# A change to a kernel

A Trainium2 kernel in raw Bass. Each change is traced through the code before it is run; then its result is given, and at the end why.

## The inputs

From the reference program:

~~~python
D_MODEL = 2048
BATCH = 1
SEQ = 256
DEPTH = 1
DEC_BATCH = 8
DEC_SEQ = 4
PAST_LEN = 2048
PAGE_SIZE = 128
MIX_WIDTH = D_MODEL
MLSTM_WIDTH = MIX_WIDTH // 2
MLSTM_HEADS = 4
MLSTM_HEAD_DIM = MLSTM_WIDTH // MLSTM_HEADS
MLSTM_CHUNK = 64
SSM_WIDTH = MIX_WIDTH - MLSTM_WIDTH
SSM_GROUP = 16
SSM_GROUPS = SSM_WIDTH // SSM_GROUP
SSM_STATE = 64
PLE_DIM = 256
PEER_HEADS = 8
PEER_KEYS = 128
PEER_EXPERTS = PEER_KEYS * PEER_KEYS
PEER_TOPK = 16
PEER_KEY_DIM = 128
PEER_BLOCK = 128
EPS = 1e-6
OFF_Q = 0
OFF_K = OFF_Q + MLSTM_WIDTH
OFF_V = OFF_K + MLSTM_WIDTH
OFF_O = OFF_V + MLSTM_WIDTH
OFF_I = OFF_O + MLSTM_WIDTH
OFF_F = OFF_I + MLSTM_HEADS
OFF_U = OFF_F + MLSTM_HEADS
IN_COLS = OFF_U + SSM_WIDTH
kernel_name = 'hymba_mlstm_s5_peer_decode_step'
~~~

The reference program's inputs, by name, type and shape:

~~~text
x_prompt: float32 [1, 256, 2048]
x_sample: float32 [8, 4, 2048]
state_mlstm_C: float32 [1, 8, 4, 256, 256]
state_mlstm_n: float32 [1, 8, 4, 256]
state_mlstm_m: float32 [1, 8, 4]
state_ssm_re: float32 [1, 8, 64, 64]
state_ssm_im: float32 [1, 8, 64, 64]
p_prompt: float32 [1, 1, 256, 256]
p_sample: float32 [1, 8, 4, 256]
norm_mix: float32 [1, 2048]
w_in: float32 [1, 2048, 5128]
b_igate: float32 [1, 4]
b_fgate: float32 [1, 4]
mlstm_norm: float32 [1, 1024]
ssm_A_re: float32 [1, 64, 64]
ssm_A_im: float32 [1, 64, 64]
ssm_B_re: float32 [1, 64, 64, 16]
ssm_B_im: float32 [1, 64, 64, 16]
ssm_C_re: float32 [1, 64, 16, 64]
ssm_C_im: float32 [1, 64, 16, 64]
ssm_D: float32 [1, 64, 16]
ssm_log_dt: float32 [1, 64]
w_glu: float32 [1, 1024, 1024]
b_glu: float32 [1, 1024]
w_out: float32 [1, 2048, 2048]
norm_ffn: float32 [1, 2048]
peer_w_q: float32 [1, 2048, 1024]
peer_keys: float32 [1, 8, 2, 128, 64]
peer_u: float32 [1, 16384, 2048]
peer_v: float32 [1, 16384, 2048]
norm_ple: float32 [1, 2048]
w_ple_gate: float32 [1, 2048, 2048]
w_ple_proj: float32 [1, 256, 2048]
norm_final: float32 [2048]
~~~

## The kernel

This version passes the check below. Parts that the changes do not touch are left out, as marked.

~~~python
from contextlib import ExitStack
import math
# ... lines 3 to 8 stand in the diff
AX = mybir.AxisListType
P = 128
D = 2048
KD = D // P
TP, NB, NS = 256, 8, 4
TS = NB * NS
T = TP + TS
TOK = [(0, 128), (128, 128), (256, TS)]
H, DH = 4, 256
MW = H * DH
G, SP_, GC = 64, 64, 16
NJ = G * SP_ // P
CH = 16
NCH = TP // CH
PH, PK, TK = 8, 128, 16
PLE = 256
EPS = 1e-6
WB = 256
# ... lines 27 to 29 left out
O_Z = 2 * NJ * T
O_U = O_Z + 32 * T
O_MIX = O_U + 8 * T
O_EX = O_MIX + 16 * T
# ... lines 34 to 42 stand in the diff
    def do(self, ins, sem=None):
        s = self.chain if sem is None else sem
        ins.then_inc(s, 1)
        self.n[s.name] = self.n.get(s.name, 0) + 1
        self.open[s.name] = s
    def settle(self):
        for name, s in self.open.items():
            n = self.n[name]
            if self.per is not None:
                i, per = self.per
                self.eng.wait_ge(s, i * per.get(name, 0) + n)
            else:
                self.eng.wait_ge(s, n)
        self.open = {}
    def loop(self, i, per):
        self.per, self.at = (i, per), dict(self.n)
    def leave(self, trips):
        per = self.per[1]
        for name, n in self.n.items():
            assert n - self.at.get(name, 0) == per.get(name, 0), (name, n - self.at.get(name, 0))
            self.n[name] = self.at.get(name, 0) + trips * per.get(name, 0)
        self.per = None
def build(nc, ins, outs):
# ... lines 66 to 79 stand in the diff
        ones = sb("ones", [P, P])
        iota = sb("iota", [P, P])
        gv = sb("gv", [P, 88])
        rstd = sb("rstd", [P, T])
        rs = sb("rs", [P, T])
        gel = sb("gel", [P, 2, T])
# ... lines 86 to 90 left out
        par = ex3[:, 0, 200:208]
# ... lines 92 to 97 stand in the diff
            if len(shape) == 2:
                ap = ap.rearrange("p (a b) -> p a b", b=shape[1])
            elif len(shape) == 3:
                ap = ap.rearrange("p (a b c) -> p a b c", b=shape[1], c=shape[2])
            return ap
# ... lines 103 to 105 left out
        zT = wk(O_Z, 32, T)
        uT = wk(O_U, 8, T)
        mix = wk(O_MIX, 16, T)
# ... lines 109 to 125 left out
        ds = bass.ds
# ... lines 127 to 135 left out
        def pe_linear(pe, name, rhs):
            base, nb, kt = STREAM[name]
            def blk(i, s, first):
                pe.wait_ge(sem(f"w_in{s}"), 16 * (base // 2 + 1) + i * 16)
                for c in range(2):
                    if not first:
                        pe.wait_ge(sem("mm_freed"), i * 4 + (2 * base + 2 * s + c - 3))
                    for k in range(kt):
                        m = pe.matmul(ps[2 * s + c][:, 0:T],
                                      ring[:, s, k * WB + c * P:k * WB + (c + 1) * P], rhs[:, k, :],
                                      start=(k == 0), stop=(k == kt - 1))
                    m.then_inc(sem("mm_done"), 1)
            i0 = 0
            if base == 0:
                blk(0, 0, True)
                blk(0, 1, True)
                i0 = 1
            with pe.Fori(i0, nb // 2) as i:
                blk(i, 0, False)
                blk(i, 1, False)
        def act_norm(act, n):
            for q in range(4):
                o_act.do(act.activation(nT[:, 4 * q:4 * q + 4, :], hT[:, 4 * q:4 * q + 4, :], ACT.Square),
# ... lines 159 to 172 stand in the diff
            o.settle()
            o.do(v.tensor_tensor(t, r, r, ALU.mult))
            o.settle()
            o.do(v.scalar_tensor_tensor(t, t, -0.5, x, ALU.mult, ALU.mult))
# ... lines 177 to 182 stand in the diff
            Ar, Ai, dre, th, mag, sn, sh, k, c, t, are, aim, fre, fim = R[:14]
# ... lines 184 to 325 left out
        CR = [wk(4096 * i, NB, 2, DH) for i in range(2)]
# ... lines 327 to 342 left out
        hb, hsq = r4[:, 0:2, :], r4[:, 2:4, :]
# ... lines 344 to 402 left out
            pe.wait_ge(sem("mm_freed"), 2 * (STREAM["glu"][0] + 4))
# ... lines 404 to 493 left out
        def act_mlstm(act, o):
# ... lines 495 to 507 left out
            for g in range(12):
                arr, rest = divmod(g, 6)
                i, half = divmod(rest, 2)
# ... lines 511 to 519 left out
            for h in range(H):
# ... lines 521 to 530 left out
                o.do(act.activation(hsq, hb, ACT.Square), sem("hsq_done"))
                act.wait_ge(sem("hms_ready"), h + 1)
# ... lines 533 to 538 stand in the diff
            v.wait_ge(sem("ml_in"), 32)
# ... lines 540 to 554 left out
            first = r4[:, :, TP:T:NS]
# ... lines 556 to 577 left out
            for i in range(3):
                for h in range(H):
                    n = TOK[i][1]
                    a = ktok[0:n, i, h * DH:(h + 1) * DH]
# ... lines 582 to 587 stand in the diff
                if h >= 2:
                    v.wait_ge(sem("num_done"), 2 * (h - 1))
                for i, (lo, hi, t0) in enumerate(((0, 256, 0), (256, 384, 128), (384, 416, TP))):
                    n = TOK[i][1]
                    o.do(v.tensor_scalar(S[0:n, lo:hi], r5[0:n, h, t0:t0 + hi - lo], cols[0:n, 4 * i + h:4 * i + h + 1],
                                         0.0, ALU.subtract, ALU.max), sem("sarg_ready") if i == 2 else None)
# ... lines 594 to 623 left out
                for b in range(NB):
                    v.wait_ge(sem("cn_done"), NB * h + b + 1)
                    cs = CR[h % 2][:, b].rearrange("p a b -> p (a b)")
# ... lines 627 to 631 left out
                o.do(v.tensor_tensor(ncol[:, 1:9, h, :], ntmp, ps[5][:, 2:18].rearrange("p (a b) -> p a b", b=2),
                                     ALU.add), sem("nc_read"))
                v.wait_ge(sem("hss_done"), h + 1)
                o.do(v.tensor_scalar(rs[:], ps[1][:, 0:T], 1.0 / DH, EPS, ALU.mult, ALU.add), sem("hms_ready"))
                v.wait_ge(sem("hsd_ready"), h + 1)
                newton(v, o, rstd[:], rs[:], r7[:, 0, :])
                for e in range(2):
                    o.do(v.scalar_tensor_tensor(hb[:, e, :], hb[:, e, :], gv[:, 64 + 2 * h + e:65 + 2 * h + e], rstd[:],
                                                ALU.mult, ALU.mult))
# ... lines 641 to 648 stand in the diff
        scr = wk(4352, 3, 16 * PK)
        tv = wk(10496, 16, TK)
        ti = work[:, 10752:11008].bitcast(U32).rearrange("p (a b) -> p a b", b=TK)
# ... lines 652 to 660 left out
# ... lines 661 to 708 stand in the diff
# ... lines 709 to 731 left out
            with pe.Fori(1, NP_) as i:
# ... lines 733 to 800 stand in the diff
                    act.wait_ge(sem("scr_done"), 4 * i + b + 1)
                    dst = scr[0:n, i, :].rearrange("p (h c k) -> p h c k", c=2, k=PK)[:, 4 * (b // 2):4 * (b // 2) + 4, b % 2, :]
                    o.do(act.copy(dst, ps[b][0:n, 0:512].rearrange("p (h k) -> p h k", k=PK)), sem("scr_copied"))
# ... lines 804 to 809 left out
            for q in range(3):
                o.do(act.copy(ex3[:, q, :], ps[4 + q][:, 0:T]), sem("ex3_copied"))
            with act.Fori(0, NP_) as i:
                o.loop(i, {"g_copied": 2})
                for s in range(2):
                    act.wait_ge(sem("g_done"), i * 2 + (s + 1))
# ... lines 816 to 851 stand in the diff
                o.settle()
                def best16(src, m, val, idx):
                    for half in range(2):
# ... lines 855 to 903 left out
            with v.Fori(1, NP_) as i:
                o.loop(i, {"oh_ready": 2, "dve_own": 14})
                for s in range(2):
                    onehots(i, s, False)
# ... lines 908 to 942 stand in the diff
# ... lines 943 to 946 left out
# ... lines 947 to 965 stand in the diff
# ... lines 966 to 968 left out
        def pe_tail(pe):
            pe.wait_ge(sem("p_in"), 48)
            pe.wait_ge(sem("pv_added"), 16)
            for i, (t0, n) in enumerate(TOK):
                for c in range(2):
                    m = pe.transpose(ps[c][:, t0:t0 + n], pN[0:n, i, c * P:(c + 1) * P], ident[0:n, 0:n])
            m.then_inc(sem("pt_done"), 1)
            pe_norm(pe, 2)
# ... lines 977 to 992 stand in the diff
                        pe.wait_ge(sem("e_copied"), c - 1)
# ... lines 994 to 996 left out
# ... lines 997 to 1005 stand in the diff
# ... lines 1006 to 1009 left out
                for j in range(4):
# ... lines 1011 to 1037 stand in the diff
                i, q = divmod(g, 4)
                n = TOK[i][1]
# ... lines 1040 to 1057 stand in the diff
                n = TOK[i][1]
# ... lines 1059 to 1062 left out
        def _(sp):
            for i, (t0, n) in enumerate(TOK):
                src = ins["x_prompt"][0, t0:t0 + n, :] if i < 2 else ins["x_sample"].rearrange("b s d -> (b s) d")
                sp.dma_start(xin[0:n, i, :], src).then_inc(sem(f"x_in{i}"), 16)
            v = sem("vec_in")
            at = 0
# ... lines 1069 to 1076 left out
            def weights(name, src, c0):
                base, nb, kt = STREAM[name]
                w = src.rearrange("(k p) n -> p k n", p=P)
                first = 0
                if base == 0:
                    for s in range(2):
                        sp.dma_start(ring[:, s, 0:kt * WB].rearrange("p (k n) -> p k n", n=WB),
                                     w[:, :, c0 + s * WB:c0 + (s + 1) * WB]).then_inc(sem(f"w_in{s}"), 16)
                    first = 1
                with sp.Fori(first, nb // 2) as i:
                    for s in range(2):
                        sp.wait_ge(sem("mm_done"), i * 4 + 2 * (base + s) - 2)
                        sp.dma_start(ring[:, s, 0:kt * WB].rearrange("p (k n) -> p k n", n=WB),
                                     w[:, :, ds(i * (2 * WB) + (c0 + s * WB), WB)]).then_inc(sem(f"w_in{s}"), 16)
            w_in = ins["w_in"][0]
            s5 = sem("s5_in")
            for q, name in enumerate(AB):
                sp.dma_start(r32[0:NJ, q, :], ins[name][0].rearrange("(j g) p -> j (g p)", g=2)).then_inc(s5, 16)
            sp.dma_start(dtr[0:NJ, :], ins["ssm_log_dt"][0].rearrange("(j g) -> j g", g=2)).then_inc(s5, 16)
            for q, name in enumerate(("re", "im")):
                sp.dma_start(Bn[q], ins[f"ssm_B_{name}"][0].rearrange("(j g) p c -> (g p) j c", g=2)).then_inc(s5, 16)
                sp.dma_start(Cn[q], ins[f"ssm_C_{name}"][0].rearrange("(u r) c p -> (r c) u p", r=8)).then_inc(s5, 16)
# ... lines 1099 to 1102 left out
            weights("u", w_in, 4 * MW + 8)
# ... lines 1104 to 1111 stand in the diff
        def _(pool):
# ... lines 1113 to 1141 left out
        def _(pe):
# ... lines 1143 to 1157 left out
            pe.wait_ge(sem("n_ready"), KD)
# ... lines 1159 to 1177 left out
            for g in range(8):
                src, q, half = [Bbd, Cbd][g // 4], (g // 2) % 2, g % 2
# ... lines 1180 to 1191 left out
            pe.wait_ge(sem("mm_freed"), 8)
# ... lines 1193 to 1220 left out
            pe_linear(pe, "glu", uT)
# ... lines 1222 to 1231 stand in the diff
        def _(act):
            o_act.eng = act
# ... lines 1234 to 1247 left out
            def copy_tiles(name, dst, fn=None):
                base, nb, kt = STREAM[name]
                def one(i, b, peeled=False):
                    act.wait_ge(sem("mm_done"), i * 4 + (2 * base + b + 1))
                    src = ps[b][:, 0:T]
                    d = dst[:, b, :] if peeled else dst[:, ds(i * 4 + b, 1), :]
                    if not peeled:
                        src = src.unsqueeze(1)
                    o.do(act.copy(d, src), sem("mm_freed"))
# ... lines 1257 to 1269 left out
            for g in range(8):
                dst = [BT, CT][g // 4][(g // 2) % 2]
                half = g % 2
# ... lines 1273 to 1285 left out
            o.do(act.copy(sout[:, 2:6, :], ps[7][:, 0:512].rearrange("p (a b) -> p a b", b=P)), sem("sout_ready"))
            o.do(act.activation(zT[:, 24:32, :], zT[:, 24:32, :], ACT.Sigmoid), sem("og_ready"))
            base = STREAM["glu"][0]
            for c in range(8):
                act.wait_ge(sem("mm_done"), 2 * base + c + 1)
                if c >= 2:
                    act.wait_ge(sem("glu_ready"), c - 1)
# ... lines 1293 to 1300 stand in the diff
        def _(v):
# ... lines 1302 to 1318 left out
            for u in range(8):
                v.wait_ge(sem("y_done"), u + 1)
                o.do(v.scalar_tensor_tensor(uT[:, u, :], uT[:, u, :], gv[:, 80 + u:81 + u], ps[4 + u % 2][:, 0:T],
                                            ALU.mult, ALU.add), sem("y_sum"))
            base = STREAM["glu"][0]
            for c in range(8):
# ... lines 1325 to 1340 stand in the diff
        "p_prompt", "p_sample", "norm_mix", "w_in", "b_igate", "b_fgate", "mlstm_norm", "ssm_A_re", "ssm_A_im",
        "ssm_B_re", "ssm_B_im", "ssm_C_re", "ssm_C_im", "ssm_D", "ssm_log_dt", "w_glu", "b_glu", "w_out", "norm_ffn",
# ... lines 1343 to 1346 left out
def kernel(**inputs):
# ... lines 1348 to 1351 left out
    arrays, ins = {}, {}
    for name in _INS:
        a = np.ascontiguousarray(inputs[name])
        arrays[f"in_{name}"] = a
        ins[name] = nc.dram_tensor(f"in_{name}", a.shape, mybir.dt.from_np(a.dtype), kind="ExternalInput").ap()
# ... lines 1357 to 1360 left out
~~~

## The check

Each version is built for the chip and then run in the instruction-level simulator with its race detector on. The run must end, and the outputs must be finite and agree with the reference within bounds. A version can fail by a data race, a semaphore race, a deadlock, NaN or inf, wrong values, a read of memory that it has not written, or a refusal by the build. The simulator fills memory that was never written with NaN and refuses most reads of bytes that still belong to an earlier tile.

## Change 1, to the kernel above

~~~diff
--- before.py
+++ after.py
@@ -3,6 +3,7 @@
 import concourse.bass as bass
 from concourse import mybir
 F32 = mybir.dt.float32
+F32R = mybir.dt.float32r
 U32 = mybir.dt.uint32
 ALU = mybir.AluOpType
 ACT = mybir.ActivationFunctionType
@@ -34,9 +35,13 @@
 WORK = P * T
 assert O_EX + 8 * T == WORK
 STREAM, _n = {}, 0
-for _name, _blocks, _kt in (("u", 4, KD), ("z", 16, KD), ("glu", 4, 8), ("out", 8, KD), ("wq", 4, KD)):
+for _name, _blocks, _kt in (("u", 4, KD), ("z", 16, KD), ("glu", 4, 8)):
     STREAM[_name] = (_n, _blocks, _kt)
     _n += _blocks
+TRIPLE, _n = {}, 0
+for _name, _tiles in (("out", KD), ("wq", 8), ("U", PK), ("gate", KD)):
+    TRIPLE[_name] = (_n, _tiles)
+    _n += _tiles
 class Own:
     def __init__(self, eng, chain):
         self.eng, self.chain, self.n, self.open, self.per = eng, chain, {}, {}, None
@@ -66,14 +71,17 @@
     ctx = ExitStack()
     with ctx:
         def sb(name, shape, dt=F32):
-            return ctx.enter_context(nc.sbuf_tensor(name, shape, dt))
+            base = nc.sbuf_base
+            t = ctx.enter_context(nc.sbuf_tensor(name, shape, dt))
+            sb_at[name] = -(-base // 32) * 32
+            return t
+        sb_at = {}
         sems = {}
         def sem(name):
             if name not in sems:
                 sems[name] = ctx.enter_context(nc.semaphore(name))
             return sems[name]
-        hT = sb("hT", [P, KD, T])
-        nT = sb("nT", [P, KD, T])
+        low = sb("low", [P, 2 * KD * T])
         ring = sb("ring", [P, 2, 4096])
         work = sb("work", [P, WORK])
         ident = sb("ident", [P, P])
@@ -92,6 +100,23 @@
         gb8 = ex3[0:8, 0, 208:209]
         rows8 = ex3[0:8, 1, :]
         ps = [ctx.enter_context(nc.psum_tensor(f"ps{i}", [P, 512], F32)) for i in range(8)]
+        low_at, ring_at, work_at = sb_at["low"], sb_at["ring"], sb_at["work"]
+        def alias(name, at, *shape, dt=F32R):
+            return nc.alloc_sbuf_tensor_at(name, [P, *shape], dt, offset=at)[:]
+        hT = low[:, 0:KD * T].rearrange("p (k t) -> p k t", t=T)
+        nT = low[:, KD * T:2 * KD * T].rearrange("p (k t) -> p k t", t=T)
+        mix_h = alias("mix_h", work_at + 4 * (O_Z + 8 * T), KD, T)
+        mix_l = alias("mix_l", work_at + 4 * O_MIX, KD, T)
+        ffn_h = alias("ffn_h", low_at + 4 * KD * T, KD, T)
+        ffn_l = alias("ffn_l", low_at, KD, T)
+        ple_h = alias("ple_h", work_at + 4 * 24000, KD, T)
+        ple_l = alias("ple_l", work_at + 4 * (24000 + KD * T), KD, T)
+        natural = [ring[:, 0, 2048 * s:2048 * s + 2048] for s in range(2)]
+        part_h = alias("part_h", ring_at + 16384, 4, 512)
+        part_l = alias("part_l", ring_at + 16384 + 8192, 4, 512)
+        act_h = alias("act_h", low_at + 4 * KD * T, 2, T)
+        act_l = alias("act_l", low_at + 4 * KD * T + 8 * T, 2, T)
+        spill = nc.dram_tensor("spill", [P, KD * T], F32).ap()
         def wk(off, *shape):
             n = math.prod(shape)
             ap = work[:, off:off + n]
@@ -159,14 +184,31 @@
                          sem("sq_done"))
             act.wait_ge(sem("ms_ready"), n + 1)
             o_act.do(act.activation(rstd[:], rs[:], ACT.Sqrt), sem("sd_ready"))
-        def dve_norm(v, o, n):
+        def dve_norm(v, o, n, high=None, lo=None):
             v.wait_ge(sem("ss_done"), n + 1)
             o.do(v.tensor_scalar(rs[:], ps[7][:, 0:T], 1.0 / D, EPS, ALU.mult, ALU.add), sem("ms_ready"))
             v.wait_ge(sem("sd_ready"), n + 1)
             newton(v, o, rstd[:], rs[:], gel[:, 0, :])
+            if high is not None and n == 1:
+                v.wait_ge(sem("h_spilled"), 16)
+            def lower(k):
+                v.wait_ge(sem("n_high"), (n - 1) * KD + k + 1)
+                o.do(v.tensor_tensor(lo[:, k, :], gel[:, k % 2, :], high[:, k, :].bitcast(F32), ALU.subtract),
+                     sem("n_ready"))
             for k in range(KD):
-                o.do(v.scalar_tensor_tensor(nT[:, k, :], hT[:, k, :], gv[:, 16 * n + k:16 * n + k + 1], rstd[:],
-                                            ALU.mult, ALU.mult), sem("n_ready"))
+                to = nT[:, k, :] if high is None else gel[:, k % 2, :]
+                if high is not None and k >= 2:
+                    v.wait_ge(sem("n_ready"), n * KD + k - 1)
+                o.do(v.scalar_tensor_tensor(to, hT[:, k, :], gv[:, 16 * n + k:16 * n + k + 1], rstd[:],
+                                            ALU.mult, ALU.mult), sem("n_ready" if high is None else "n_full"))
+                if high is not None and k:
+                    lower(k - 1)
+            if high is not None:
+                lower(KD - 1)
+        def act_norm_high(act, o, n, high):
+            for k in range(KD):
+                act.wait_ge(sem("n_full"), (n - 1) * KD + k + 1)
+                o.do(act.copy(high[:, k, :], gel[:, k % 2, :]), sem("n_high"))
         def newton(v, o, r, x, t):
             o.settle()
             o.do(v.reciprocal(r, r))
@@ -177,6 +219,80 @@
             o.settle()
             o.do(v.scalar_tensor_tensor(r, t, 1.5, r, ALU.add, ALU.mult))
             o.settle()
+        def in_pairs(eng, name, quarter, evac, per=None, o=None):
+            base, n = TRIPLE[name]
+            ev = evac or (lambda i, c, s: None)
+            lead = 1 if base == 0 else 0
+            quarter(0, 0, 0, 0 if base == 0 else 9)
+            if lead:
+                quarter(0, 1, 1, 1)
+                ev(0, 0, 0)
+                quarter(0, 2, 0, 9)
+                ev(0, 1, 1)
+            with eng.Fori(lead, n // 2 - 1) as i:
+                if o is not None:
+                    o.loop(i, per)
+                quarter(i, 1, 1, 9)
+                ev(i, 0, 0)
+                quarter(i, 2, 0, 9)
+                ev(i, 1, 1)
+                if o is not None:
+                    o.leave(n // 2 - 1 - lead)
+            e = n // 2 - 1
+            quarter(e, 1, 1, 9)
+            ev(e, 0, 0)
+            ev(e, 1, 1)
+        def tiles(sp, name, src):
+            base, n = TRIPLE[name]
+            lead = 0
+            if base == 0:
+                sp.wait_ge(sem("mm_done"), 2 * (STREAM["glu"][0] + STREAM["glu"][1]))
+                for s in range(2):
+                    sp.dma_start(natural[s].rearrange("p (k n) -> p k n", n=P), src(0, s)).then_inc(sem(f"nat_in{s}"), 16)
+                lead = 1
+            with sp.Fori(lead, n // 2) as i:
+                for s in range(2):
+                    sp.wait_ge(sem("low_done"), i * 8 + 4 * (base + s - 1))
+                    sp.dma_start(natural[s].rearrange("p (k n) -> p k n", n=P), src(i, s)).then_inc(sem(f"nat_in{s}"), 16)
+        def three(pe, bank, slot, k, rhs_h, rhs_l, start, stop):
+            j = (k % 4) * P
+            w_h, w_l = part_h[:, slot, j:j + P], part_l[:, slot, j:j + P]
+            pe.matmul(bank, w_h, rhs_h, start=start, stop=False)
+            pe.matmul(bank, w_h, rhs_l, start=False, stop=False)
+            return pe.matmul(bank, w_l, rhs_h, start=False, stop=stop)
+        def pe_quarter(pe, name, i, c, s, q, head, rhs_h, rhs_l):
+            base, _ = TRIPLE[name]
+            pe.wait_ge(sem("low_done"), i * 8 + (4 * (base + c) + q + 1))
+            if q == 0 and head > 1:
+                pe.wait_ge(sem("tile_freed"), i * 2 + (base + c - 1))
+            for k in range(4 * q, 4 * q + 4):
+                m = three(pe, ps[4 + s][:, 0:T], q, k, rhs_h[:, k, :], rhs_l[:, k, :], k == 0, k == KD - 1)
+            m.then_inc(sem("q_used"), 1)
+        def pe_triple(pe, name, rhs_h, rhs_l):
+            def quarter(i, c, s, head):
+                for q in range(4):
+                    pe_quarter(pe, name, i, c, s, q, head, rhs_h, rhs_l)
+            in_pairs(pe, name, quarter, None)
+        def high_parts(act, o, name, evac, per):
+            base, _ = TRIPLE[name]
+            def quarter(i, c, s, head):
+                act.wait_ge(sem(f"nat_in{s}"), i * 16 + 16 * ((base + c) // 2 + 1))
+                for q in range(4):
+                    if head > 0:
+                        act.wait_ge(sem("q_used"), i * 8 + (4 * (base + c) + q - 3))
+                    o.do(act.copy(part_h[:, q, :], natural[s][:, 512 * q:512 * q + 512]), sem("high_done"))
+            in_pairs(act, name, quarter, evac, {"high_done": 8, **per}, o)
+            o.open = {}
+        def low_parts(v, o, name, bank, evac, per):
+            base, _ = TRIPLE[name]
+            def quarter(i, c, s, head):
+                for q in range(4):
+                    v.wait_ge(sem("high_done"), i * 8 + (4 * (base + c) + q + 1))
+                    src = natural[s][:, 512 * q:512 * q + 512] if bank is None else bank(q)
+                    o.do(v.tensor_tensor(part_l[:, q, :], src, part_h[:, q, :].bitcast(F32), ALU.subtract),
+                         sem("low_done"))
+            in_pairs(v, name, quarter, evac, {"low_done": 8, **per}, o)
+            o.open = {}
         o_act = Own(None, sem("act_own"))
         def dve_s5_setup(v, o):
             R = [r32[0:NJ, q, :] for q in range(16)]
@@ -533,6 +649,13 @@
                 o.do(act.activation(rstd[:], rs[:], ACT.Sqrt), sem("hsd_ready"))
             act.wait_ge(sem("nrow_done"), 1)
             o.do(act.copy(nrow[0:72, :], ps[5][0:72, 0:P]), sem("nrow_copied"))
+        def split_mix(v, o, c0, n, name):
+            o.settle()
+            for c in range(c0, c0 + n):
+                o.do(v.tensor_copy(mix_h[:, c, :], mix[:, c, :]))
+            o.settle()
+            for c in range(c0, c0 + n):
+                o.do(v.tensor_tensor(mix_l[:, c, :], mix[:, c, :], mix_h[:, c, :].bitcast(F32), ALU.subtract), sem(name))
         def dve_mlstm(v, o):
             v.wait_ge(sem("mm_done"), 2 * (STREAM["z"][0] + STREAM["z"][1]))
             v.wait_ge(sem("ln_ready"), 1)
@@ -582,6 +705,7 @@
                     s = sem("col_copied") if (i, h) == (0, 0) else sem("kw_ready") if (i, h) == (2, H - 1) else None
                     o.do(v.tensor_scalar(a, a, cols[0:n, 12 + 4 * i + h:13 + 4 * i + h], DH ** -0.5, ALU.mult, ALU.mult), s)
             o.settle()
+            split_mix(v, o, 8, 8, "ys_split")
             v.wait_ge(sem("n0_copied"), 1)
             for h in range(H):
                 S, hs = S_[h % 2], h % 2
@@ -641,8 +765,8 @@
                 o.settle()
                 v.wait_ge(sem("og_ready"), 1)
                 for e in range(2):
-                    o.do(v.tensor_tensor(mix[:, 2 * h + e, :], hb[:, e, :], zT[:, 24 + 2 * h + e, :], ALU.mult),
-                         sem("hm_ready"))
+                    o.do(v.tensor_tensor(mix[:, 2 * h + e, :], hb[:, e, :], zT[:, 24 + 2 * h + e, :], ALU.mult))
+                split_mix(v, o, 2 * h, 2, "hm_ready")
         qpT = wk(0, 8, T)
         keyn = wk(2304, 16, 64)
         keyT = wk(3328, PH, PK)
@@ -661,48 +785,50 @@
         dense = wk(0, P, T)
         ohA = [ring[:, 1, 512 * s:512 * s + 512].rearrange("p (a b) -> p a b", b=P) for s in range(2)]
         ohB = [ring[:, 1, 1024 + 512 * s:1536 + 512 * s].rearrange("p (a b) -> p a b", b=P) for s in range(2)]
-        uN = [ring[:, 0, 2048 * s:2048 * s + 2048] for s in range(2)]
-        uX = [ring[:, 1, 2048 * s:2048 * s + 2048] for s in range(2)]
-        vR = [ring[:, s // 2, 2048 * (s % 2):2048 * (s % 2) + 2048] for s in range(4)]
         u_v = ins["peer_u"][0].rearrange("(a b) d -> a b d", b=PK)
         v_v = ins["peer_v"][0].rearrange("(a b) d -> a b d", b=PK)
-        WQ_END = 2 * sum(STREAM["wq"][:2])
+        WQ_END = sum(TRIPLE["wq"])
+        UB = TRIPLE["U"][0]
+        vh = alias("v_high", ring_at + 16384, 2, 1024)
+        vl = alias("v_low", ring_at + 16384 + 8192, 2, 1024)
         NP_ = 36
         def sp_peer(sp):
-            sp.wait_ge(sem("mm_done"), 2 * STREAM["wq"][0])
+            sp.wait_ge(sem("q_used"), 4 * KD)
             sp.dma_start(keyn, ins["peer_keys"][0].rearrange("h c k d -> k (h c) d")).then_inc(sem("key_in"), 16)
-            sp.wait_ge(sem("mm_done"), WQ_END)
+            sp.wait_ge(sem("low_done"), 4 * WQ_END)
             for s in range(2):
-                sp.dma_start(uN[s], u_v[:, s, :]).then_inc(sem(f"u_in{s}"), 16)
+                sp.dma_start(natural[s], u_v[:, s, :]).then_inc(sem(f"nat_in{s}"), 16)
             with sp.Fori(1, PK // 2) as i:
                 for s in range(2):
-                    sp.wait_ge(sem("ut_done"), i * 8 + (4 * s - 4))
-                    sp.dma_start(uN[s], u_v[:, ds(i * 2 + s, 1), :].rearrange("a b d -> a (b d)")).then_inc(
-                        sem(f"u_in{s}"), 16)
-            sp.wait_ge(sem("d_done"), PK)
+                    sp.wait_ge(sem("turned"), i * 8 + (4 * s - 4))
+                    sp.dma_start(natural[s], u_v[:, ds(i * 2 + s, 1), :].rearrange("a b d -> a (b d)")).then_inc(
+                        sem(f"nat_in{s}"), 16)
+            sp.wait_ge(sem("turned"), 4 * PK)
             for half in range(2):
                 cs = slice(half * 1024, half * 1024 + 1024)
                 first = 0
                 if half == 0:
-                    for s in range(4):
-                        sp.dma_start(vR[s].rearrange("p (a b) -> p a b", a=2), v_v[:, 2 * s:2 * s + 2, cs]).then_inc(
+                    for s in range(2):
+                        sp.dma_start(natural[s].rearrange("p (a b) -> p a b", a=2), v_v[:, 2 * s:2 * s + 2, cs]).then_inc(
                             sem(f"v_in{s}"), 16)
+                    sp.wait_ge(sem("q_used"), 4 * (UB + PK))
+                    sp.dma_start(low[:, 0:KD * T], spill).then_inc(sem("h_back"), 16)
                     first = 1
-                with sp.Fori(first, 16) as i:
-                    for s in range(4):
-                        sp.wait_ge(sem("v_done"), i * 4 + (64 * half + s - 3))
-                        sp.dma_start(vR[s].rearrange("p (a b) -> p a b", a=2), v_v[:, ds(i * 8 + 2 * s, 2), cs]).then_inc(
+                with sp.Fori(first, 32) as i:
+                    for s in range(2):
+                        sp.wait_ge(sem("vl_done"), i * 4 + (128 * half + 2 * s - 2))
+                        sp.dma_start(natural[s].rearrange("p (a b) -> p a b", a=2), v_v[:, ds(i * 4 + 2 * s, 2), cs]).then_inc(
                             sem(f"v_in{s}"), 16)
         def pe_peer(pe):
             pe.wait_ge(sem("key_in"), 16)
             for g in range(2):
                 for j in range(4):
                     h = 4 * g + j
-                    m = pe.transpose(ps[4 + g][:, j * P:(j + 1) * P], keyn[:, 2 * h:2 * h + 2, :].rearrange("p a b -> p (a b)"),
+                    m = pe.transpose(ps[g][:, j * P:(j + 1) * P], keyn[:, 2 * h:2 * h + 2, :].rearrange("p a b -> p (a b)"),
                                      ident[:])
                 m.then_inc(sem("key_done"), 1)
             pe.wait_ge(sem("key_copied"), 2)
-            pe.wait_ge(sem("mm_freed"), WQ_END)
+            pe.wait_ge(sem("tile_freed"), WQ_END)
             for i, (t0, n) in enumerate(TOK):
                 for g in range(2):
                     if i:
@@ -733,68 +859,56 @@
                 for s in range(2):
                     spread(i, s, False)
             pe.wait_ge(sem("g_copied"), 2 * NP_)
-            def turn(n2, s, off, first):
-                pe.wait_ge(sem(f"u_in{s}"), n2 * 16 + 16)
+            def turn(i, c, s, q, first=False):
+                if q == 0:
+                    pe.wait_ge(sem(f"nat_in{s}"), i * 16 + 16 * ((UB + c) // 2 + 1))
+                if not first:
+                    pe.wait_ge(sem("low_done"), i * 8 + (4 * (UB + c) + q - 3))
+                for j in range(4):
+                    k = 4 * q + j
+                    m = pe.transpose(ps[q][:, j * P:(j + 1) * P], natural[s][:, k * P:(k + 1) * P], ident[:])
+                m.then_inc(sem("turned"), 1)
+            def dots(i, c, s, last=False):
                 for q in range(4):
-                    if not first:
-                        pe.wait_ge(sem(f"ut_copied{q % 2}"), n2 * 4 + (2 * s - 2 + q // 2 + 1))
-                    for j in range(4):
-                        k = 4 * q + j
-                        m = pe.transpose(ps[q][:, j * P:(j + 1) * P], uN[s][:, k * P:(k + 1) * P], ident[:])
-                    m.then_inc(sem("ut_done"), 1)
-            def dots(n2, s, first):
-                for q in range(2):
-                    pe.wait_ge(sem(f"ut_copied{q}"), n2 * 4 + (2 * s + 2))
-                if not first:
-                    pe.wait_ge(sem("gelu_done"), n2 * 2 + (s - 1))
-                for k in range(KD):
-                    m = pe.matmul(ps[4 + s][:, 0:T], uX[s][:, k * P:(k + 1) * P], nT[:, k, :],
-                                  start=(k == 0), stop=(k == KD - 1))
-                m.then_inc(sem("d_done"), 1)
-            turn(0, 0, 0, True)
-            turn(0, 1, 0, False)
-            dots(0, 0, True)
-            turn(1, 0, 0, False)
-            dots(0, 1, True)
-            with pe.Fori(1, PK // 2 - 1) as i:
-                turn(i, 1, 0, False)
-                dots(i, 0, False)
-                turn(i + 1, 0, 0, False)
-                dots(i, 1, False)
-            e = PK // 2 - 1
-            turn(e, 1, 0, False)
-            dots(e, 0, False)
-            dots(e, 1, False)
-            pe.wait_ge(sem("act_ready"), PK)
-            pe.wait_ge(sem("gelu_done"), PK)
+                    if q < 2:
+                        turn(i, c, s, q + 2)
+                    elif not last:
+                        turn(i, c + 1, 1 - s, q - 2)
+                    pe_quarter(pe, "U", i, c, s, q, 9, ffn_h, ffn_l)
+            turn(0, 0, 0, 0, True)
+            turn(0, 0, 0, 1, True)
+            with pe.Fori(0, PK // 2 - 1) as i:
+                dots(i, 0, 0)
+                dots(i, 1, 1)
+            dots(PK // 2 - 1, 0, 0)
+            dots(PK // 2 - 1, 1, 1, True)
+            pe.wait_ge(sem("tile_freed"), UB + PK)
             for half in range(2):
                 if half:
                     pe.wait_ge(sem("pv_added"), 8)
-                def four(i, kind):
-                    for s in range(4):
-                        pe.wait_ge(sem(f"v_in{s}"), i * 16 + (256 * half + 16))
-                        for b in range(2):
-                            for c in range(8):
-                                m = pe.matmul(ps[c][:, 0:T], vR[s][:, b * 1024 + c * P:b * 1024 + (c + 1) * P],
-                                              work[:, ds(i * (8 * T) + (2 * s + b) * T, T)],
-                                              start=(kind == 0 and s == 0 and b == 0),
-                                              stop=(kind == 2 and s == 3 and b == 1))
+                def pair(i, kind):
+                    for s in range(2):
+                        pe.wait_ge(sem("vl_done"), i * 2 + (128 * half + s + 1))
+                        pe.wait_ge(sem("al_done"), i * 2 + (128 * half + s + 1))
+                        st_, sp_ = kind == 0 and s == 0, kind == 2 and s == 1
+                        for c in range(8):
+                            w_h, w_l = vh[:, s, c * P:(c + 1) * P], vl[:, s, c * P:(c + 1) * P]
+                            pe.matmul(ps[c][:, 0:T], w_h, act_h[:, s, :], start=st_, stop=False)
+                            pe.matmul(ps[c][:, 0:T], w_h, act_l[:, s, :], start=False, stop=False)
+                            m = pe.matmul(ps[c][:, 0:T], w_l, act_h[:, s, :], start=False, stop=sp_)
                         m.then_inc(sem("v_done"), 1)
-                four(0, 0)
-                with pe.Fori(1, 15) as i:
-                    four(i, 1)
-                four(15, 2)
+                pair(0, 0)
+                with pe.Fori(1, PK // 2 - 1) as i:
+                    pair(i, 1)
+                pair(PK // 2 - 1, 2)
         def act_peer(act, o):
-            base, nb, _k = STREAM["wq"]
-            with act.Fori(0, nb // 2) as i:
-                o.loop(i, {"mm_freed": 4})
-                for b in range(4):
-                    act.wait_ge(sem("mm_done"), i * 4 + (2 * base + b + 1))
-                    o.do(act.copy(qpT[:, ds(i * 4 + b, 1), :], ps[b][:, 0:T].unsqueeze(1)), sem("mm_freed"))
-                o.leave(nb // 2)
+            def copy_q(i, c, s):
+                act.wait_ge(sem("q_used"), i * 8 + 4 * (TRIPLE["wq"][0] + c + 1))
+                o.do(act.copy(work[:, ds(i * (2 * T) + c * T, T)], ps[4 + s][:, 0:T]), sem("tile_freed"))
+            high_parts(act, o, "wq", copy_q, {"tile_freed": 2})
             for g in range(2):
                 act.wait_ge(sem("key_done"), g + 1)
-                o.do(act.copy(keyT[:, 4 * g:4 * g + 4, :], ps[4 + g][:, 0:512].rearrange("p (a b) -> p a b", b=P)),
+                o.do(act.copy(keyT[:, 4 * g:4 * g + 4, :], ps[g][:, 0:512].rearrange("p (a b) -> p a b", b=P)),
                      sem("key_copied"))
             for i, (t0, n) in enumerate(TOK):
                 for b in range(4):
@@ -816,36 +930,39 @@
                     o.do(act.copy(dense[:, :, ds(i * 8 + 4 * s, 4)], ps[s][:, 0:512].rearrange("p (t k) -> p k t", k=P)),
                          sem("g_copied"))
                 o.leave(NP_)
-            def turned(i, s, first):
-                if not first:
-                    act.wait_ge(sem("d_done"), i * 2 + (s - 1))
-                for q in (0, 2):
-                    act.wait_ge(sem("ut_done"), i * 8 + (4 * s + q + 1))
-                    o.do(act.copy(uX[s][:, 512 * q:512 * q + 512], ps[q][:, 0:512]), sem("ut_copied0"))
-            def gelu(i, s, first):
-                act.wait_ge(sem("d_done"), i * 2 + (s + 1))
-                if not first:
-                    act.wait_ge(sem("act_ready"), i * 2 + (s - 1))
+            def high(i, c, s, head):
+                for q in range(4):
+                    act.wait_ge(sem("turned"), i * 8 + (4 * c + q + 1))
+                    act.wait_ge(sem("q_used"), i * 8 + (4 * (UB + c) + q - 3))
+                    o.do(act.copy(part_h[:, q, :], ps[q][:, 0:512]), sem("high_done"))
+            def gelu(i, c, s):
+                act.wait_ge(sem("q_used"), i * 8 + 4 * (UB + c + 1))
+                act.wait_ge(sem("tile_freed"), i * 2 + (UB + c - 1))
                 o.do(act.activation(gel[:, s, :], ps[4 + s][:, 0:T], ACT.Gelu_apprx_tanh), sem("gelu_done"))
-            turned(0, 0, True)
-            turned(0, 1, True)
-            gelu(0, 0, True)
-            turned(1, 0, False)
-            gelu(0, 1, True)
-            with act.Fori(1, PK // 2 - 1) as i:
-                o.loop(i, {"ut_copied0": 4, "gelu_done": 2})
-                turned(i, 1, False)
-                gelu(i, 0, False)
-                turned(i + 1, 0, False)
-                gelu(i, 1, False)
-                o.leave(PK // 2 - 2)
-            e = PK // 2 - 1
-            turned(e, 1, False)
-            gelu(e, 0, False)
-            gelu(e, 1, False)
+            in_pairs(act, "U", high, gelu, {"high_done": 8, "gelu_done": 2}, o)
             o.open = {}
+            act.wait_ge(sem("q_used"), 4 * (UB + PK))
+            act.wait_ge(sem("tile_freed"), UB + PK)
+            for half in range(2):
+                def four(i, head):
+                    for s in range(4):
+                        if s % 2 == 0:
+                            act.wait_ge(sem(f"v_in{s // 2}"), i * 16 + (16 * 32 * half + 16))
+                        if not (head and s < 2):
+                            act.wait_ge(sem("v_done"), i * 4 + (128 * half + s - 1))
+                        o.do(act.copy(vh[:, s % 2, :], natural[s // 2][:, 1024 * (s % 2):1024 * (s % 2) + 1024]),
+                             sem("vh_done"))
+                        o.do(act.copy(act_h[:, s % 2, :], work[:, ds(i * (4 * T) + s * T, T)]), sem("ah_done"))
+                if half == 0:
+                    four(0, True)
+                with act.Fori(1 - half, 32) as i:
+                    o.loop(i, {"vh_done": 4, "ah_done": 4})
+                    four(i, False)
+                    o.leave(31 + half)
+                o.open = {}
         def dve_peer(v, o):
             hr = "p (h r) -> p h r"
+            low_parts(v, o, "wq", None, None, {})
             for i, (t0, n) in enumerate(TOK):
                 v.wait_ge(sem("scr_copied"), 4 * i + 4)
                 s3 = scr[0:n, i, :].rearrange("p (a k) -> p a k", k=PK)
@@ -908,35 +1025,28 @@
                 o.leave(NP_ - 1)
             o.open = {}
             v.wait_ge(sem("g_copied"), 2 * NP_)
-            def turned(i, s, first):
-                if not first:
-                    v.wait_ge(sem("d_done"), i * 2 + (s - 1))
-                for q in (1, 3):
-                    v.wait_ge(sem("ut_done"), i * 8 + (4 * s + q + 1))
-                    o.do(v.tensor_copy(uX[s][:, 512 * q:512 * q + 512], ps[q][:, 0:512]), sem("ut_copied1"))
-            def gate(i, s):
-                v.wait_ge(sem("gelu_done"), i * 2 + (s + 1))
-                a = work[:, ds(i * (2 * T) + s * T, T)]
-                o.do(v.tensor_tensor(a, a, gel[:, s, :], ALU.mult), sem("act_ready"))
-            turned(0, 0, True)
-            turned(0, 1, True)
-            gate(0, 0)
-            turned(1, 0, False)
-            gate(0, 1)
-            with v.Fori(1, PK // 2 - 1) as i:
-                o.loop(i, {"ut_copied1": 4, "act_ready": 2})
-                turned(i, 1, False)
-                gate(i, 0)
-                turned(i + 1, 0, False)
-                gate(i, 1)
-                o.leave(PK // 2 - 2)
-            e = PK // 2 - 1
-            turned(e, 1, False)
-            gate(e, 0)
-            gate(e, 1)
-            o.open = {}
+            def gate(i, c, s):
+                v.wait_ge(sem("gelu_done"), i * 2 + (c + 1))
+                a = work[:, ds(i * (2 * T) + c * T, T)]
+                o.do(v.tensor_tensor(a, a, gel[:, s, :], ALU.mult), sem("tile_freed"))
+            low_parts(v, o, "U", lambda q: ps[q][:, 0:512], gate, {"tile_freed": 2})
             for half in range(2):
-                v.wait_ge(sem("v_done"), 64 * (half + 1))
+                def four(i):
+                    for s in range(4):
+                        v.wait_ge(sem("vh_done"), i * 4 + (128 * half + s + 1))
+                        o.do(v.tensor_tensor(vl[:, s % 2, :], natural[s // 2][:, 1024 * (s % 2):1024 * (s % 2) + 1024],
+                                             vh[:, s % 2, :].bitcast(F32), ALU.subtract), sem("vl_done"))
+                        v.wait_ge(sem("ah_done"), i * 4 + (128 * half + s + 1))
+                        o.do(v.tensor_tensor(act_l[:, s % 2, :], work[:, ds(i * (4 * T) + s * T, T)],
+                                             act_h[:, s % 2, :].bitcast(F32), ALU.subtract), sem("al_done"))
+                with v.Fori(0, 32) as i:
+                    o.loop(i, {"vl_done": 4, "al_done": 4})
+                    four(i)
+                    o.leave(32)
+                o.open = {}
+                v.wait_ge(sem("v_done"), 128 * (half + 1))
+                if half == 0:
+                    v.wait_ge(sem("h_back"), 16)
                 for c in range(8):
                     h = hT[:, 8 * half + c, :]
                     o.do(v.tensor_tensor(h, h, ps[c][:, 0:T], ALU.add), sem("pv_added"))
@@ -947,19 +1057,19 @@
         yout = wk(8192, 3, D)
         def sp_tail(sp):
             w = ins["w_ple_gate"][0].rearrange("(k p) n -> p k n", p=P)
-            sp.wait_ge(sem("v_done"), 128)
+            sp.wait_ge(sem("v_done"), 256)
             for i, (t0, n) in enumerate(TOK):
                 src = ins["p_prompt"][0, 0, t0:t0 + n, :] if i < 2 else ins["p_sample"][0].rearrange("b s d -> (b s) d")
                 sp.dma_start(pN[0:n, i, :], src).then_inc(sem("p_in"), 16)
             for s in range(2):
-                sp.dma_start(ring[:, s, :].rearrange("p (k n) -> p k n", n=WB), w[:, :, s * WB:(s + 1) * WB]).then_inc(
-                    sem(f"pw_in{s}"), 16)
+                sp.dma_start(natural[s].rearrange("p (k n) -> p k n", n=P), w[:, :, s * P:(s + 1) * P]).then_inc(
+                    sem(f"nat_in{s}"), 16)
             sp.dma_start(proj, ins["w_ple_proj"][0].rearrange("(k p) n -> p k n", p=P)).then_inc(sem("proj_in"), 16)
-            with sp.Fori(1, 4) as i:
+            with sp.Fori(1, KD // 2) as i:
                 for s in range(2):
-                    sp.wait_ge(sem("gate_mm"), i * 4 + (2 * s - 2))
-                    sp.dma_start(ring[:, s, :].rearrange("p (k n) -> p k n", n=WB),
-                                 w[:, :, ds(i * (2 * WB) + s * WB, WB)]).then_inc(sem(f"pw_in{s}"), 16)
+                    sp.wait_ge(sem("low_done"), i * 8 + 4 * (TRIPLE["gate"][0] + s - 1))
+                    sp.dma_start(natural[s].rearrange("p (k n) -> p k n", n=P), w[:, :, ds(i * 256 + s * P, P)]).then_inc(
+                        sem(f"nat_in{s}"), 16)
             for i, (t0, n) in enumerate(TOK):
                 dst = outs[0][0, t0:t0 + n, :] if i < 2 else outs[1].rearrange("b s d -> (b s) d")
                 for q in range(2):
@@ -977,16 +1087,6 @@
             pe.wait_ge(sem("pt_copied"), 1)
             pe.wait_ge(sem("n_ready"), 3 * KD)
             pe.wait_ge(sem("proj_in"), 16)
-            def pair(i, first):
-                for s in range(2):
-                    pe.wait_ge(sem(f"pw_in{s}"), i * 16 + 16)
-                    for c in range(2):
-                        if not first:
-                            pe.wait_ge(sem("sig_done"), i * 4 + (2 * s + c - 3))
-                        for k in range(KD):
-                            m = pe.matmul(ps[2 * s + c][:, 0:T], ring[:, s, k * WB + c * P:k * WB + (c + 1) * P],
-                                          nT[:, k, :], start=(k == 0), stop=(k == KD - 1))
-                        m.then_inc(sem("gate_mm"), 1)
             def embed(c8):
                 for c in range(2 * c8, 2 * c8 + 2):
                     if c >= 2:
@@ -997,9 +1097,8 @@
                     m.then_inc(sem("e_done"), 1)
             for c8 in range(8):
                 embed(c8)
-            pair(0, True)
-            with pe.Fori(1, 4) as i:
-                pair(i, False)
+            pe.wait_ge(sem("e_copied"), KD)
+            pe_triple(pe, "gate", ple_h, ple_l)
             pe_norm(pe, 3)
             pe.wait_ge(sem("n_ready"), 4 * KD)
             for g in range(12):
@@ -1011,27 +1110,23 @@
                     m = pe.transpose(ps[g % 4][0:n, j * P:(j + 1) * P], nT[:, 4 * q + j, t0:t0 + n], ident[:])
                 m.then_inc(sem("yt_done"), 1)
         eT = wk(14336, KD, T)
+        sg = wk(19000, 2, T)
         def act_tail(act, o):
             act.wait_ge(sem("pt_done"), 1)
             for c in range(2):
                 o.do(act.copy(pT[:, c, :], ps[c][:, 0:T]), sem("pt_copied") if c else None)
             act.wait_ge(sem("pv_added"), 16)
             act_norm(act, 2)
+            act_norm_high(act, o, 2, ple_h)
             for c in range(KD):
                 act.wait_ge(sem("e_done"), c + 1)
                 o.do(act.copy(eT[:, c, :], ps[4 + c % 2][:, 0:T]), sem("e_copied"))
-            def sig(i, first):
-                for b in range(4):
-                    act.wait_ge(sem("gate_mm"), i * 4 + (b + 1))
-                    if not (first and b < 2):
-                        act.wait_ge(sem("gate_used"), i * 4 + (b - 1))
-                    o.do(act.activation(gel[:, b % 2, :], ps[b][:, 0:T], ACT.Sigmoid), sem("sig_done"))
+            def sig(i, c, s):
+                b = TRIPLE["gate"][0]
+                act.wait_ge(sem("q_used"), i * 8 + 4 * (b + c + 1))
+                o.do(act.activation(sg[:, s, :], ps[4 + s][:, 0:T], ACT.Sigmoid), sem("sig_done"))
             o.open = {}
-            sig(0, True)
-            with act.Fori(1, 4) as i:
-                o.loop(i, {"sig_done": 4})
-                sig(i, False)
-                o.leave(3)
+            high_parts(act, o, "gate", sig, {"sig_done": 2})
             act.wait_ge(sem("h_added"), KD)
             act_norm(act, 3)
             for g in range(0, 12, 2):
@@ -1040,18 +1135,18 @@
                 act.wait_ge(sem("yt_done"), g + 1)
                 o.do(act.copy(yout[0:n, i, 512 * q:512 * q + 512], ps[g % 4][0:n, 0:512]), sem("y_out0"))
         def dve_tail(v, o):
-            dve_norm(v, o, 2)
+            dve_norm(v, o, 2, ple_h, ple_l)
             v.wait_ge(sem("e_copied"), KD)
-            with v.Fori(0, 4) as i:
-                o.loop(i, {"gate_used": 4, "h_added": 4})
-                for b in range(4):
-                    v.wait_ge(sem("sig_done"), i * 4 + (b + 1))
-                    e = eT[:, ds(i * 4 + b, 1), :]
-                    h = hT[:, ds(i * 4 + b, 1), :]
-                    o.do(v.tensor_tensor(e, e, gel[:, b % 2:b % 2 + 1, :], ALU.mult), sem("gate_used"))
-                    o.settle()
-                    o.do(v.tensor_tensor(h, h, e, ALU.add), sem("h_added"))
-                o.leave(4)
+            def gated(i, c, s):
+                v.wait_ge(sem("sig_done"), i * 2 + (c + 1))
+                e = work[:, ds(i * (2 * T) + (14336 + c * T), T)]
+                h = low[:, ds(i * (2 * T) + c * T, T)]
+                o.do(v.tensor_tensor(e, e, sg[:, s, :], ALU.mult), sem("tile_freed"))
+                o.settle()
+                o.do(v.tensor_tensor(h, h, e, ALU.add), sem("h_added"))
+            low_parts(v, o, "gate", None, gated, {"tile_freed": 2, "h_added": 2})
+            o.open = {}
+            v.wait_ge(sem("h_added"), KD)
             dve_norm(v, o, 3)
             for g in range(1, 12, 2):
                 i, q = divmod(g, 4)
@@ -1104,8 +1199,10 @@
             weights("z", w_in, 0)
             weights("glu", ins["w_glu"][0], 0)
             sp_mlstm(sp)
-            weights("out", ins["w_out"][0], 0)
-            weights("wq", ins["peer_w_q"][0], 0)
+            tiles(sp, "out", lambda i, c: ins["w_out"][0].rearrange("(k p) n -> p k n", p=P)[:, :, ds(i * 256 + c * P, P)])
+            sp.wait_ge(sem("tile_freed"), KD)
+            sp.dma_start(spill, low[:, 0:KD * T]).then_inc(sem("h_spilled"), 16)
+            tiles(sp, "wq", lambda i, c: ins["peer_w_q"][0].rearrange("(k p) n -> p k n", p=P)[:, :, ds(i * 256 + c * P, P)])
             sp_peer(sp)
             sp_tail(sp)
         @block.gpsimd
@@ -1222,10 +1319,11 @@
             pe_mlstm(pe)
             pe.wait_ge(sem("glu_ready"), 8)
             pe.wait_ge(sem("hm_ready"), 2 * H)
-            pe_linear(pe, "out", mix)
+            pe.wait_ge(sem("ys_split"), 8)
+            pe_triple(pe, "out", mix_h, mix_l)
             pe_norm(pe, 1)
             pe.wait_ge(sem("n_ready"), 2 * KD)
-            pe_linear(pe, "wq", nT)
+            pe_triple(pe, "wq", ffn_h, ffn_l)
             pe_peer(pe)
             pe_tail(pe)
         @block.scalar
@@ -1293,8 +1391,10 @@
                 o.do(act.activation(gel[:, c % 2, :], ps[c % 4][:, 0:T], ACT.Sigmoid, bias=gv[:, 72 + c:73 + c]),
                      sem("mm_freed"))
             act_mlstm(act, o)
-            act.wait_ge(sem("mm_freed"), 2 * (STREAM["out"][0] + STREAM["out"][1]))
+            high_parts(act, o, "out", None, {})
+            act.wait_ge(sem("tile_freed"), KD)
             act_norm(act, 1)
+            act_norm_high(act, o, 1, ffn_h)
             act_peer(act, o)
             act_tail(act, o)
         @block.vector
@@ -1325,16 +1425,13 @@
                 v.wait_ge(sem("mm_freed"), 2 * base + c + 1)
                 o.do(v.tensor_tensor(mix[:, 8 + c, :], uT[:, c, :], gel[:, c % 2, :], ALU.mult), sem("glu_ready"))
             dve_mlstm(v, o)
-            base, nb, _k = STREAM["out"]
-            with v.Fori(0, nb // 2) as i:
-                o.loop(i, {"mm_freed": 4})
-                for b in range(4):
-                    v.wait_ge(sem("mm_done"), i * 4 + (2 * base + b + 1))
-                    h = hT[:, ds(i * 4 + b, 1), :]
-                    o.do(v.tensor_tensor(h, h, ps[b][:, 0:T].unsqueeze(1), ALU.add), sem("mm_freed"))
-                o.leave(nb // 2)
-            o.settle()
-            dve_norm(v, o, 1)
+            def add(i, c, s):
+                v.wait_ge(sem("q_used"), i * 8 + (4 * c + 4))
+                h = low[:, ds(i * (2 * T) + c * T, T)]
+                o.do(v.tensor_tensor(h, h, ps[4 + s][:, 0:T], ALU.add), sem("tile_freed"))
+            low_parts(v, o, "out", None, add, {"tile_freed": 2})
+            o.settle()
+            dve_norm(v, o, 1, ffn_h, ffn_l)
             dve_peer(v, o)
             dve_tail(v, o)
 _INS = ["x_prompt", "x_sample", "state_mlstm_C", "state_mlstm_n", "state_mlstm_m", "state_ssm_re", "state_ssm_im",
~~~

### Trace

1. Hunks in order.
 - F32R is added. STREAM loses out and wq. TRIPLE gives bases out 0 (16 tiles), wq 16 (8), U 24 (128), gate 152 (16).
 - `low` replaces hT and nT. Aliases are laid over work, ring and low, and a DRAM `spill` is added.
 - `dve_norm` gains a high/low form using gel, `n_full`, `n_high`.
 - `in_pairs`, `tiles`, `three`, `pe_quarter`, `high_parts`, `low_parts` touch natural (ring half 0), part_h/part_l (ring half 1), banks 4/5, and `nat_in`, `high_done`, `low_done`, `q_used`, `tile_freed`.
 - `split_mix` is added, and the peer, tail and out passes are rewritten on these. `gate_used` is replaced by `tile_freed`.

2. Ranges. T=288, so O_Z=18432, O_U=27648, O_MIX=29952. mix_h covers 20736..25344, which is zT rows 8..23 (k and v). mix_l covers mix itself. Is a live k row overwritten? Head h writes mix_h rows 2h and 2h+1, which are zT rows 8+2h and 9+2h, the k of the head just finished. Rows 8..15 of mix_h cover v, written after ktok scaling. The waits on the v transposes are on lines left out, so nothing is claimed there. `mix_l = mix - mix_h` runs in place after a settle.

3. Ring halves. natural[0] and natural[1] fill the first 16384 bytes. part_h and part_l take 8192 each of the second. For `out`, tiles 0 and 1 load once `mm_done` reaches 2*(20+4)=48, so glu has left the ring. At i=1, s=0 the wait is `low_done` >= 4, so tile 0 is fully subtracted; at i=7, s=1 it is 56, tile 13. ACT waits `nat_in1` >= 16 for tile 1 and `nat_in0` >= 32 for tile 2. Both match.

4. part_h reuse. Tile 1 quarter 0 waits `q_used` >= 4+0-3 = 1, so PE has used tile 0 quarter 0. part_l follows through `high_done`. PE waits `low_done` >= 4c+q+1. Banks 4/5: tile 2 waits `tile_freed` >= 1, tile 0 evacuated. Closed.

5. Norm 1. ffn_l lies on hT. Does it destroy h? `h_spilled` is awaited, and lower(k) comes after n_high(k+1), which follows n_full(k+1), so hT[k] has been read. gel slot k%2 is reused after n_ready >= 16+k-1, which is lower(k-2). The restore waits `q_used` >= 4*(24+128), and DVE waits `h_back`. h survives.

6. U pass. The first loads wait `low_done` >= 96. Turn of tile c, bank q waits `low_done` >= 4*(24+c)+q-3, so the bank was read. The gelu of tile c waits `tile_freed` >= 24+c-1: 16 from DVE (out), 8 from ACT (wq), then DVE's gates. For c=2 this gives 25, gate 0 done. The absolute constants count both engines.

7. V pass. Tile t waits `v_done` >= t-1 before vh and act_h are rewritten. For tile 2 that is 1, for tile 127 it is 126. natural slot 0 at i=1 waits `vl_done` >= 2. Half 1 starts at 126 and 128. These agree with two tiles per slot.

8. Operands. Matmul operands are F32R on both sides. ACT and DVE write the F32R aliases from F32, and subtractions read the high part through bitcast. Outputs stay within one bank (288 columns). GpSimd gets no new work. Tail ranges: yout 8192..14336, eT 14336..18944, sg 19000..19576, ple_h 24000..28608, ple_l to 33216, disjoint.

9. Bookkeeping in Own. `do` counts only what this Own issued: `self.n[s.name] = self.n.get(s.name, 0) + 1`. `settle` waits `i * per.get(name, 0) + n`. Which settle covers a semaphore that two engines raise? In `out`, `add` has no settle, and only DVE has raised `tile_freed` by then. In wq ACT raises it 8 times (`copy_q`), through ACT's own Own. In U DVE raises it 128 times with no settle, and `o.open = {}` follows.

10. The gate pass has one. `gated` reads:
 `o.do(v.tensor_tensor(e, e, sg[:, s, :], ALU.mult), sem("tile_freed"))`
 `o.settle()`
 `o.do(v.tensor_tensor(h, h, e, ALU.add), sem("h_added"))`
 DVE's count on entry is 16+128=144, while the semaphore stands at 16+8+128=152. At i=0, c=0 the mult makes the count 145 and the semaphore 153 on completion. Settle waits `tile_freed` >= 145, already true at 152. Middle trip i=3, c=0: the wait is 6+145=151 and completion is at 159. Last tile: the wait is 160, completion 168. Every wait is met eight increments early.

11. Does another open name cover the mult? `low_done` counts only subtractions issued before it. `h_added` at c=1 counts an earlier add. No DVE instruction stands between mult and add, and `sig_done` is awaited before the mult. The old code used `gate_used`, raised by DVE alone, so its settle was exact. The Trainium skill's Vector engine page says the DRAIN does not make a same-engine read after write safe and that a semaphore or one intervening op removes the stale read. The add's read of e is therefore unordered with the mult's write.

12. Could the earlier code's `mm_freed` have hidden the same miscount? There, settle after the out pass was also short, but `ss_done` ordered the later reads through ACT and PE. Here the reader is the very next instruction.

13. Weighing. Pair counts, slot reuse and the h spill hold. The fault of steps 10 and 11 is present on each of the 16 gate tiles on every schedule. Because the increments that meet the wait are all long past, it should appear as an unordered write and read of e in SBUF, before any values are compared. The forecast is a data race in the gate tail.

Verdict before the run: it fails with a data race (chance of passing: 8 in 100).

### Result

The version failed with a data race.

~~~text
RaceCondition: Single-core race (core 0)
READ(work) without proper synchronization with prior op WRITE(work) which is DVE instruction #3198, but this READ is only synchronized with DVE instructions through #3197.
Prior Instruction I-6617 : DVE TensorTensor out=[dt.float32@work_set:R[DVE_tmp_6624][[36864, 128], [1, 288]]] in=[dt.float32@work_set:R[DVE_tmp_6624][[36864, 128], [1, 288]], dt.float32@work_set+19000:[[36864, 128], [1, 288]]] op=AluOpType.mult  update:S[tile_freed]++1
Current Instruction I-6632 : DVE TensorTensor out=[dt.float32@low_set:R[DVE_tmp_6635][[9216, 128], [1, 288]]] in=[dt.float32@low_set:R[DVE_tmp_6635][[9216, 128], [1, 288]], dt.float32@work_set:R[DVE_tmp_6624][[36864, 128], [1, 288]]] op=AluOpType.add  update:S[h_added]++1
~~~

## Trying a fix

Steps 10 and 11 found it: DVE write #3198 is the mult, I-6617, raising `tile_freed`; I-6632 is the add reading `work`, synchronized only through #3197. The settle omits ACT's eight increments. The repair is to wait for the total, base 152 plus tiles; no other printed settle needs it.

~~~diff
--- before.py
+++ after.py
@@ -1143,5 +1143,5 @@
                 h = low[:, ds(i * (2 * T) + c * T, T)]
                 o.do(v.tensor_tensor(e, e, sg[:, s, :], ALU.mult), sem("tile_freed"))
-                o.settle()
+                v.wait_ge(sem("tile_freed"), i * 2 + (TRIPLE["gate"][0] + c + 1))
                 o.do(v.tensor_tensor(h, h, e, ALU.add), sem("h_added"))
             low_parts(v, o, "gate", None, gated, {"tile_freed": 2, "h_added": 2})
~~~

Tile 0 now waits for 153 and tile 15 for 168, exactly the values their mults produce, so each add follows its own write. Dropping the settle also drops waits on `low_done` and earlier `h_added`, but the add reads neither `part_l` nor another tile's `h`, and `h_added` is awaited before the last norm. No cycle arises, because the awaited mult is already issued. The remaining risk is a later fault in the final norm or output, or wrong values. Chance of passing: 84 in 100.

The patched version passed the check.

The run bears out that waiting for the full `tile_freed` total cures the fault; the patched version was not run on a chip. The patch is neither an added fence nor a quieted check: each add now waits for exactly its own multiply. It keeps the whole change and gives up the settle's other waits, which the add does not need. No other printed place has to be mended for this slip.

## Why change 1 failed

A threshold taken from one engine's count does not prove that engine's last instruction complete when another engine's increments can already stand in the same semaphore. `Own.do` and `settle` compute such a threshold here. The Trainium skill's Vector engine page makes it matter: the DRAIN does not make a same-engine read after write safe, and the tail of a just-written tile was measured stale with no semaphore. Before the change `gate_used`, raised by DVE alone, protected these lines. A chip could read stale columns of `e`, but the measured read took only the tail, while this add reads the whole row from its first column (not run).

The trace in hindsight. The forecast was right, by the real cause: steps 9 to 11 decided it, and the count recounted there is the one that the repair corrects. The run agrees with step 11 that no other name in the settle covers the multiply. Step 2 left the v transposes to lines left out; the simulator raised nothing there.

To carry over. When a change moves an instruction's increment onto a semaphore that another engine also raises, recompute every helper wait whose threshold counts only one engine's increments, above all where the next instruction on the same engine reads the result.
